# A change to a kernel

A Trainium2 kernel in Tile. Each change is traced through the code before it is run; then its result is given, and at the end why.

## The inputs

From the reference program:

~~~python
D_MODEL = 1024
BATCH = 1
SEQ = 512
DEPTH = 2
HEAD_DIM = 64
SWA_HEADS = 6
SWA_KV_HEADS = 2
SWA_GROUP = SWA_HEADS // SWA_KV_HEADS
SWA_WINDOW = 128
DIL_WINDOWS = (128, 512, 2048)
DIL_RATES = (1, 4, 16)
DIL_GROUPS = 3
DIL_HEADS_PER_GROUP = 2
DIL_HEADS = DIL_GROUPS * DIL_HEADS_PER_GROUP
MEM_HEADS = 4
MEM_LEN = 256
N_BUCKETS = 32
MAX_DISTANCE = 2048
SELF_HEADS = SWA_HEADS + DIL_HEADS
FFN_DIM = 2816
BLOCK = 128
N_BRANCH = 3
N_SANDWICH = 6
EPS = 1e-6
A_Q = SWA_HEADS * HEAD_DIM
A_KV = SWA_KV_HEADS * HEAD_DIM
B_W = DIL_HEADS * HEAD_DIM
C_W = MEM_HEADS * HEAD_DIM
P_IN = A_Q + 2 * A_KV + 3 * B_W + C_W
kernel_name = "hybrid_swa_dilated_memory_macaron_block"
_drawn_inputs = setup_inputs
def setup_inputs(seed: int = 0) -> dict:
    key = jax.random.key(seed)
    ks = jax.random.split(key, 20)
    f32 = jnp.float32
    def nrm(k, shape, fan_in):
        return jax.random.normal(k, shape, f32) * (fan_in ** -0.5)
    return {
        "x": jax.random.normal(ks[0], (BATCH, SEQ, D_MODEL), f32),
        "mem": jax.random.normal(ks[1], (BATCH, MEM_LEN, D_MODEL), f32),
        "rel_bias": 0.5 * jax.random.normal(ks[2], (N_BUCKETS, SELF_HEADS), f32),
        "norm_gain": 1.0 + 0.05 * jax.random.normal(ks[3], (DEPTH, N_SANDWICH, D_MODEL), f32),
        "mem_norm_gain": 1.0 + 0.05 * jax.random.normal(ks[4], (DEPTH, D_MODEL), f32),
        "w_ffn1_in": nrm(ks[5], (DEPTH, D_MODEL, 2 * FFN_DIM), D_MODEL),
        "w_ffn1_out": nrm(ks[6], (DEPTH, FFN_DIM, D_MODEL), FFN_DIM),
        "w_in": nrm(ks[7], (DEPTH, D_MODEL, P_IN), D_MODEL),
        "sinks": 0.5 * jax.random.normal(ks[8], (DEPTH, SWA_HEADS), f32),
        "w_mem_kv": nrm(ks[9], (DEPTH, D_MODEL, 2 * C_W), D_MODEL),
        "w_gate": nrm(ks[10], (DEPTH, D_MODEL, N_BRANCH * D_MODEL), D_MODEL),
        "b_gate": 0.01 * jax.random.normal(ks[11], (DEPTH, N_BRANCH, D_MODEL), f32),
        "w_br_a": nrm(ks[12], (DEPTH, A_Q, D_MODEL), A_Q),
        "w_br_b": nrm(ks[13], (DEPTH, B_W, D_MODEL), B_W),
        "w_br_c": nrm(ks[14], (DEPTH, C_W, D_MODEL), C_W),
        "w_o": nrm(ks[15], (DEPTH, D_MODEL, D_MODEL), D_MODEL),
        "w_ffn2_in": nrm(ks[16], (DEPTH, D_MODEL, 2 * FFN_DIM), D_MODEL),
        "w_ffn2_out": nrm(ks[17], (DEPTH, FFN_DIM, D_MODEL), FFN_DIM),
    }
def setup_inputs(seed=0):
    import zlib
    import numpy as np
    out = dict(_drawn_inputs(seed))
    spreads = {}
    factors = {'sinks': 5.46, 'b_gate': 8.0}
    for name, (base, spread) in spreads.items():
        noise = np.random.default_rng([zlib.crc32(name.encode()), seed]).standard_normal(out[name].shape)
        drawn = base * np.exp(spread * noise) if base else spread * noise
        out[name] = __import__('jax').numpy.asarray(drawn.astype(out[name].dtype))
    for name, factor in factors.items():
        out[name] = (out[name] * factor).astype(out[name].dtype)
    return out
~~~

## The kernel

This version passes the check below. Parts that the changes do not touch are left out, as marked.

~~~python
import heapq
from contextlib import ExitStack, contextmanager
import concourse.bass as bass
import concourse.tile as tile
from concourse import mybir
from concourse._compat import with_exitstack
F32 = mybir.dt.float32
F32R = mybir.dt.float32r
AF = mybir.ActivationFunctionType
ALU = mybir.AluOpType
PSUM = bass.MemoryType.PSUM
P = 128
S = 512
HF = 256
KD = 8
DEPTH = 2
EPS = 1e-6
N_BIG, N_RAW, N_WH, N_WL = 63, 7, 4, 4
AHEAD = 300
# ... lines 20 to 24 left out
N_OH = 1084
class Plan:
    ENGINES = ("tensor", "vector", "scalar", "gpsimd", "sync")
    class _Engine:
        def __init__(self, plan, name):
            self._plan, self._name = plan, name
        def __getattr__(self, op):
            return lambda *a, **k: self._plan._record(self._name, op, a, k)
    class _Pool:
        def __init__(self, plan, pool, bufs, turns):
            self.plan, self.pool, self.bufs, self.turns = plan, pool, bufs, turns
        def tile(self, shape, dtype, name, tag="t", bufs=None):
            kw = {} if bufs is None else {"bufs": bufs}
            t = self.pool.tile(shape, dtype, tag=tag, name=name, **kw)
            home = (self.pool.name if hasattr(self.pool, "name") else id(self.pool), tag)
            self.plan.home[t.tensor.name] = home
            self.plan.slots[home] = bufs or self.bufs
            self.plan.turns[home] = self.turns
            return t
    def __init__(self, tc, ctx):
# ... lines 45 to 51 stand in the diff
        kw = {"space": space} if space is not None else {}
        return Plan._Pool(self, self.ctx.enter_context(self.tc.tile_pool(name=name, bufs=bufs, **kw)), bufs, turns)
    @contextmanager
    def ranked(self, delta):
        at = self.rank
# ... lines 57 to 62 stand in the diff
        yield
        self.also = set()
    @staticmethod
    def _box(ap):
        dims = [tuple(d) for d in ap.ap]
# ... lines 68 to 76 left out
        for _, c in list(ap.ap)[1:]:
            n *= c
        return n
    def _record(self, engine, op, a, k):
# ... lines 81 to 87 left out
        preds, tiles = set(self.also), set()
        for group, write in ((ins, False), (outs, True)):
            for ap in group:
                if ap.tensor.name not in self.home:
                    continue
                name, p0, p1, f0, f1 = self._box(ap)
# ... lines 94 to 106 left out
        self.ops.append((engine, op, a, k, cost, preds, [t for t in tiles if t in self.home], self.rank))
# ... lines 108 to 131 left out
    def run(self):
# ... lines 133 to 136 left out
        uses, first, last = {}, {}, {}
        for i, (_, _, _, _, _, preds, tiles, rank) in enumerate(ops):
# ... lines 139 to 145 left out
        queue, place = {}, {}
# ... lines 147 to 185 left out
        while len(order) < n:
# ... lines 187 to 224 left out
            while events and events[0][0] <= now:
                _, kind, i = heapq.heappop(events)
# ... lines 227 to 243 left out
def trunk(ctx, tc, xT, memT, rel, gains, mgains, sinks, bgate, w1i, w1o, wz, wkv, wg, wbr, wo, w2i, w2o,
# ... lines 245 to 248 left out
    big = pool("big", N_BIG)
    raw = pool("raw", N_RAW, turns=True)
    whp = pool("whp", N_WH, turns=True)
    wlp = pool("wlp", N_WL, turns=True)
    scr = pool("scr", 10)
    sml = pool("sml", 4)
    mmp = pool("mmp", 4, PSUM, turns=True)
    scp = pool("scp", 2, PSUM, turns=True)
    ptp = pool("ptp", 1, PSUM, turns=True)
    op = pool("op", 1, PSUM, turns=True)
    dram = pool("dram", 1, bass.MemoryType.DRAM)
    def bank(pool_, name):
        return pool_.tile([P, 512], F32, tag="b", name=name)
# ... lines 262 to 269 stand in the diff
    nc.vector.memset(ones, 1.0)
    warm = const.tile([P, 1], F32, tag="warm", name="warm")
    nc.scalar.activation(warm, ones, AF.Silu)
    mhalf = const.tile([P, 8], F32, tag="mhalf", name="mhalf")
    nc.vector.memset(mhalf, -0.5)
    mg = const.tile([P, DEPTH * KD], F32, tag="mg", name="mg")
# ... lines 276 to 284 left out
    def gcol(l, n, f):
        c = (l * 6 + n) * KD + f
        return gt[:, c:c + 1]
    def parts2(r, n, nm):
        h = whp.tile([P, 1024], F32R, tag="wh", name="wh_" + nm)
        lo = wlp.tile([P, 1024], F32R, tag="wl", name="wl_" + nm)
        nc.scalar.copy(h[:, :n], r[:, :n])
        nc.vector.tensor_tensor(lo[:, :n], r[:, :n], h[:, :n].bitcast(F32), op=ALU.subtract)
        return h, lo
    def load(src, nm):
# ... lines 295 to 301 stand in the diff
                nc.sync.dma_start(r[:, :kk * n].rearrange("p (k n) -> p k n", n=n), src[:, k0:k0 + kk])
                h, lo = parts2(r, kk * n, f"{nm}_{k0}")
                res += [(h[:, k * n:(k + 1) * n], lo[:, k * n:(k + 1) * n]) for k in range(kk)]
        return res
    class Block:
        def __init__(self, src, c0, c, nm):
            self.src, self.c0, self.c, self.nm, self.raws = src, c0, c, nm, {}
        def raw(self, i, j):
            if (i, j) not in self.raws:
                n = self.c * 256
                r = raw.tile([P, 1024], F32, tag="raw", name=f"raw{i}{j}_{self.nm}")
                nc.sync.dma_start(r[:, :n], self.src[2 * i + j, :, self.c0 * 256:self.c0 * 256 + n])
                self.raws[i, j] = r
            return self.raws[i, j]
        def sum(self, a, b, op, nm):
            n = self.c * 256
            s = raw.tile([P, 1024], F32, tag="raw", name=f"{nm}_{self.nm}")
            nc.gpsimd.tensor_tensor(s[:, :n], a[:, :n], b[:, :n], op=op)
            return s
        def parts(self, r, nm):
            return parts2(r, self.c * 256, f"{nm}_{self.nm}")
    def at(w, p, b):
# ... lines 324 to 330 stand in the diff
        t1, t3, t2, t4 = ta[:, :HF], ta[:, HF:], tb[:, :HF], tb[:, HF:]
        nc.gpsimd.tensor_tensor(t1, b12, b11, op=ALU.subtract)
        nc.gpsimd.tensor_tensor(t2, b22, t1, op=ALU.subtract)
        nc.gpsimd.tensor_tensor(t3, b22, b12, op=ALU.subtract)
        nc.gpsimd.tensor_tensor(t4, b21, t2, op=ALU.subtract)
        f = {}
        def two(src, keys, n):
            h = big.tile([P, S], F32R, tag="b", name=f"fh_{keys[0]}{nm}")
            if n == HF:
                hh, hl = h[:, :HF], h[:, HF:]
            else:
                hh, hl = h, big.tile([P, S], F32R, tag="b", name=f"fl_{keys[0]}{nm}")
            nc.scalar.copy(hh, src)
# ... lines 344 to 351 stand in the diff
    def product(bk, w, pairs, key, first):
        for p, f in enumerate(pairs):
            for b in range(2):
                dst = bk[:, b * HF:(b + 1) * HF]
                wh, wl = at(w, p, b)
                xh, xl = f[key]
                end = p == len(pairs) - 1 and b == 1
                nc.tensor.matmul(dst, wh, xh, start=first and p == 0 and b == 0, stop=False, skip_group_check=not first)
# ... lines 360 to 366 stand in the diff
            w7 = blk.parts(s3, "s3")
            s1 = blk.sum(blk.raw(1, 0), blk.raw(1, 1), ALU.add, "s1")
            w5 = blk.parts(s1, "s1")
            s2 = blk.sum(s1, a11, ALU.subtract, "s2")
            w6 = blk.parts(s2, "s2")
            w2 = blk.parts(blk.raw(0, 1), "a12")
            w4 = blk.parts(blk.raw(1, 1), "a22")
            s4 = blk.sum(blk.raw(0, 1), s2, ALU.subtract, "s4")
            w3 = blk.parts(s4, "s4")
        A, D = bank(mmp, "A" + nm), bank(mmp, "D" + nm)
        C, B = bank(mmp, "C" + nm), bank(mmp, "B" + nm)
# ... lines 378 to 384 left out
        nc.vector.tensor_tensor(fg, fg, C, op=ALU.add)
# ... lines 386 to 394 left out
    def split(src, nm):
        h = big.tile([P, S], F32R, tag="b", name="h_" + nm)
        lo = big.tile([P, S], F32R, tag="b", name="l_" + nm)
        nc.scalar.copy(h, src)
        nc.vector.tensor_tensor(lo, src, h.bitcast(F32), op=ALU.subtract)
        return h, lo
    def mm3(dst, w, wc, x, tok, first, last):
        wh, wl = w
        xh, xl = x
        nc.tensor.matmul(dst, wh[:, wc], xh[:, tok], start=first, stop=False)
        nc.tensor.matmul(dst, wh[:, wc], xl[:, tok], start=False, stop=False)
        nc.tensor.matmul(dst, wl[:, wc], xh[:, tok], start=False, stop=last)
    ALL = slice(0, S)
    HALVES = (slice(0, HF), slice(HF, S))
    def cols(j):
        return slice(j * P, (j + 1) * P)
    def group(specs, xs, tok, kouter, nm):
        n = tok.stop - tok.start
        per = 512 // n if kouter else 1
        res = []
        for i in range(len(specs)):
            if i % per == 0:
                b = bank(mmp, f"{nm}{i}")
            res.append(b[:, i % per * n:(i % per + 1) * n])
        K = len(xs)
        if kouter:
            order = [(k, i) for k in range(K) for i in range(len(specs))]
        else:
            order = [(k, i) for i in range(len(specs)) for k in range(K)]
        for k, i in order:
            w, j = specs[i]
            mm3(res[i], w[k], cols(j), xs[k], tok, k == 0 and i % per == 0, k == K - 1 and i % per == per - 1)
        return res
    def rstd_cols(accs, n, nm):
        c = n // P
        st = bank(ptp, "st_" + nm)
        for i in range(c):
            for j, a in enumerate(accs):
                nc.tensor.matmul(st[:, i:i + 1], a[:, i * P:(i + 1) * P], ones, start=j == 0,
                                 stop=j == len(accs) - 1)
        v = sml.tile([P, 4], F32, tag="var", name="var_" + nm)
        nc.vector.tensor_scalar(v[:, :c], st[:, :c], 1.0 / (KD * P), EPS, op0=ALU.mult, op1=ALU.add)
# ... lines 437 to 570 stand in the diff
                nc.scalar.activation(s, A[:, :HF], AF.Silu)
                nc.vector.tensor_tensor(u[0][:, HALVES[0]], A[:, HF:], s, op=ALU.mult)
            def others(i, half, x, y):
                t = x if (i, half) == (1, 1) else big.tile([P, S], F32, tag="b", name="c")
                nc.vector.tensor_tensor(t, x, y, op=ALU.add)
                nc.scalar.activation(t[:, :HF], t[:, :HF], AF.Silu)
                nc.vector.tensor_tensor(u[i][:, HALVES[half]], t[:, :HF], t[:, HF:], op=ALU.mult)
            quarters(blk, h.pairs, f"{g}{nm}", c11, others)
            return u
        def take(s, key, src, first):
            if first:
                acc[s][key] = big.tile([P, S], F32, tag="b", name=f"{key}{s}{nm}")
# ... lines 583 to 585 left out
        def weights(blk, keys, have):
            res = {}
            for key in keys:
# ... lines 589 to 594 left out
                if key == "s4":
                    have["s4"] = blk.sum(blk.raw(0, 1), have["s2"], ALU.subtract, "s4")
                src = have[key] if key[0] == "s" else blk.raw(int(key[1]) - 1, int(key[2]) - 1)
                res[key] = blk.parts(src, key)
            return res
        def out_chunk(ci, pairs):
            c0, cn = CHUNKS[ci]
# ... lines 602 to 608 stand in the diff
                take(s, "E", A, first)
                product(D, w["s3"], pairs, "t3", True)
                take(s, "F", D, first)
                product(C, w["s1"], pairs, "t1", True)
                take(s, "F", C, False)
                product(B, w["s2"], pairs, "t2", True)
                take(s, "E", B, False)
                product(A, w["a12"], pairs, "b21", False)
                take(s, "A", A, first)
                product(D, w["a22"], pairs, "t4", False)
                take(s, "D", D, first)
                product(C, w["s4"], pairs, "b22", False)
# ... lines 621 to 632 stand in the diff
                product(A, w["a11"], pairs, "b11", True)
                take(s, "E", A, False)
                product(D, w["s3"], pairs, "t3", True)
                take(s, "F", D, False)
                product(B, w["s2"], pairs, "t2", True)
                take(s, "E", B, False)
                nc.vector.tensor_tensor(acc[s]["D"], acc[s]["D"], acc[s]["E"], op=ALU.add)
                for key in "FC":
                    nc.gpsimd.tensor_tensor(acc[s][key], acc[s][key], acc[s]["E"], op=ALU.add)
                product(A, w["a12"], pairs, "b21", False)
# ... lines 643 to 675 stand in the diff
                u = gated(g)
                pairs.append(combine(u[0], u[1], f"u{g}{nm}"))
                if g == 1 and aside is not None:
                    aside()
            if ci < len(CHUNKS) - 1:
                out_chunk(ci, pairs)
# ... lines 682 to 709 stand in the diff
        t = scr.tile([P, HF], F32, tag="s", name=f"mem{f}{nm}")
        nc.sync.dma_start(t, memT[f * P:(f + 1) * P, :])
        return t
# ... lines 713 to 719 stand in the diff
        nc.scalar.copy(Rm, b[:, :HF])
    def memory(l):
        hs = []
        with nc.ranked(-AHEAD):
            for f in range(KD):
                m = mem_tile(f, f"l{l}")
                t = big.tile([P, 2, HF], F32R, tag="b", name=f"mh{f}{l}")
# ... lines 727 to 731 left out
        kc = big.tile([P, 2, HF], F32, tag="b", name=f"kc{l}")
# ... lines 733 to 739 left out
        for j in range(2):
            p = b[:, j * HF:(j + 1) * HF]
            for k in range(KD):
                mm3(p, hs[k], cols(j), w[k], slice(0, HF), k == 0, k == KD - 1)
            nc.scalar.activation(vc[:, j], p, AF.Copy, scale=rm[:, j:j + 1])
        return kc, vc
    bt = dram.tile([5, P, S], F32, tag="bt", name="bt")
# ... lines 747 to 783 stand in the diff
            nc.sync.dma_start(t, bt[i])
            BT.append(t)
        def z_at(nme, half):
            rate = {"qb1": 4, "kb1": 4, "vb1": 4, "qb2": 16, "kb2": 16, "vb2": 16}.get(nme, 1)
            if nme not in Z:
                Z[nme] = big.tile([P, S], F32, tag="b", name=f"{nme}{nm}")
            if rate == 1:
                return Z[nme][:, HALVES[half]], lambda v: v
# ... lines 792 to 804 stand in the diff
                    o, v = z_at(names[2 * b], 0)
                    nc.scalar.copy(o, v(A[:, b * HF:(b + 1) * HF]))
            def others(i, half, x, y):
                for b in range(2):
                    o, v = z_at(names[2 * b + i], half)
                    c = slice(b * HF, (b + 1) * HF)
                    nc.vector.tensor_tensor(o, v(x[:, c]), v(y[:, c]), op=ALU.add)
            quarters(Block(wz[l, u], 0, 4, f"z{u}{nm}"), h.pairs, f"z{u}{nm}", c11, others)
# ... lines 813 to 819 left out
        def soft(nblk, src, bias, scol, name):
            mx = sml.tile([P, 4], F32, tag="mx", name="mx" + name, bufs=6)
            for i, (sp, w) in enumerate(src):
                if bias is not None:
                    s = scr.tile([P, 256], F32, tag="s", name="s" + name)
                    nc.vector.tensor_tensor_reduce(out=s[:, :w], in0=sp, in1=bias[:, bias.shape[1] - w:],
                                                   scale=1.0, scalar=-3e38, op0=ALU.add, op1=ALU.max,
# ... lines 827 to 830 left out
            nm_ = sml.tile([P, 4], F32, tag="nm", name="nm" + name, bufs=6)
# ... lines 832 to 856 left out
        def parts(g):
            return slice(64 * g, 64 * g + 64), slice(64 - 64 * g, 128 - 64 * g)
# ... lines 859 to 959 left out
        def attend_dil(V):
# ... lines 961 to 993 left out
            lo = sml.tile([P, 4, 2], F32, tag="lo", name="lo" + nm)
# ... lines 995 to 1007 left out
            for gi in range(3):
# ... lines 1009 to 1011 left out
                    lhs = sml.tile([P, 2, 64], F32, tag="fl", name=f"fl{gi}{i}{nm}")
# ... lines 1013 to 1015 left out
                ob = big.tile([P, S], F32, tag="b", name=f"obn{gi}{nm}")
                rate = (1, 4, 16)[gi]
                if rate == 1:
                    nc.vector.tensor_tensor(ob, t, b, op=ALU.mult)
                else:
                    nc.vector.tensor_tensor(ob.rearrange("p (i r) -> p r i", r=rate),
                                            t.rearrange("p (r i) -> p r i", r=rate),
# ... lines 1023 to 1031 stand in the diff
        z_group(3, ["vb1", "qb2", "kb2", "vb2"])
        vb = [token_major(f"vb{i}") for i in range(3)]
        attend_dil(vb)
        last_exp = [i for i, o in enumerate(nc.ops) if o[1] == "activation" and o[2][2] == AF.Exp]
        G, M = {}, []
        order = [("a", 0), ("a", 1), ("a", 2), ("b", 0), ("b", 1), ("b", 2), ("c", 0), ("c", 1)]
        spans = {0: (0, 3), 1: (3, 6), 2: (6, 8)}
        def gates(u):
            blocks = [divmod(2 * u + b, 3) for b in range(2)]
# ... lines 1041 to 1062 left out
        def merge(fp):
            w = load(wbr[l, fp], f"br{fp}{nm}")
            for j in range(2):
                f = 2 * fp + j
                acc = None
                for br in (2, 0, 1):
# ... lines 1069 to 1072 left out
                    if acc is None:
                        acc = t
                    else:
                        nc.gpsimd.tensor_tensor(acc, acc, t, op=ALU.add)
                M.append(acc)
        for u in range(6):
            gates(u)
# ... lines 1080 to 1111 stand in the diff
          450, 609, 825, 1117, 1513]
def _constants():
    import numpy as np
    p = np.arange(P)[:, None]
    x = np.arange(P)[None, :]
    cs = np.zeros((P, C_N), np.float32)
    cs[:, C_ID:C_ID + P] = p == x
# ... lines 1119 to 1126 left out
    oh = np.zeros((33, N_OH), np.float32)
# ... lines 1128 to 1136 left out
def kernel(**inputs):
# ... lines 1138 to 1141 left out
    L = DEPTH
    cs, oh = _constants()
# ... lines 1144 to 1152 left out
    wi = a["w_in"].reshape(L, 8, P, 2048)
    qa = wi[..., :384].reshape(L, 8, P, 2, 3, 64).transpose(0, 1, 2, 4, 3, 5).reshape(L, 8, P, 3, P)
    rest = wi[..., 384:].reshape(L, 8, P, 13, P)
    ka, va, qb, kb, vb, qc = (rest[:, :, :, i:j] for i, j in ((0, 1), (1, 2), (2, 5), (5, 8), (8, 11), (11, 13)))
    order = [qc, qa, ka, va, qb[:, :, :, 0:1], kb[:, :, :, 0:1], vb[:, :, :, 0:1], qb[:, :, :, 1:2],
             kb[:, :, :, 1:2], vb[:, :, :, 1:2], qb[:, :, :, 2:3], kb[:, :, :, 2:3], vb[:, :, :, 2:3]]
    wz = quarters(np.concatenate(order, axis=3), 4)
# ... lines 1160 to 1183 left out
    for name, v in arrays.items():
        v = np.ascontiguousarray(v)
        ins[f"in_{name}"] = v
        args.append(nc.dram_tensor(f"in_{name}", v.shape, mybir.dt.from_np(v.dtype), kind="ExternalInput").ap())
    args.append(nc.dram_tensor("out_xT", (1024, S), F32, kind="ExternalOutput").ap())
# ... lines 1189 to 1192 left out
~~~

## The check

Each version is built for the chip and then run in the instruction-level simulator with its race detector on. The run must end, and the outputs must be finite and agree with the reference within bounds. A version can fail by a data race, a semaphore race, a deadlock, NaN or inf, wrong values, a read of memory that it has not written, or a refusal by the build. The simulator fills memory that was never written with NaN and refuses most reads of bytes that still belong to an earlier tile. Tile gives a tile its slot at its first write; tiles of one tag take their slots in the order in which the code first writes them, while other ready work may be reordered; a deadlock over slots is found when the kernel is built. The race detector takes semaphore waits and drains, with what follows from them, as order. Queue order serves between TensorE's matmuls and transposes, except in the row-tile case below; on another engine it does not order a compute instruction's write after an earlier compute instruction's read, whatever the distance. It also counts as data races, when nothing orders them, two engines on one PSUM bank and 32-partition quadrant, reads included; two matmuls from different row tiles of one tiling mode into one bank and quadrant; and two Pool instructions in which different Q7 cores both read or both write the same 16 partitions, the cores being counted from each operand's start partition. A wait on an engine's compute instruction covers its earlier compute instructions. Most reads of SBUF or PSUM bytes last written under another tensor's name are refused, padding included.

## Change 1, to the kernel above

~~~diff
--- before.py
+++ after.py
@@ -45,7 +45,7 @@
         self.tc, self.ctx = tc, ctx
         self.ops, self.hist = [], {}
         self.home, self.slots, self.turns = {}, {}, {}
-        self.rank, self.also = 0, set()
+        self.rank, self.low, self.also = 0, -1 << 30, set()
         for e in self.ENGINES:
             setattr(self, e, Plan._Engine(self, e))
     def pool(self, name, bufs, space=None, turns=False):
@@ -57,6 +57,12 @@
         self.rank = at + delta
         yield
         self.rank = at
+    @contextmanager
+    def ahead(self, delta):
+        at = self.rank
+        self.rank = max(at + delta, self.low)
+        yield
+        self.low, self.rank = self.rank, at
     @contextmanager
     def behind(self, ops):
         self.also = set(ops)
@@ -262,8 +268,15 @@
     gt = const.tile([P, DEPTH * 6 * KD], F32, tag="gt", name="gt")
     with nc.ranked(-2 * AHEAD):
         nc.sync.dma_start(gt, gains)
-    X = [None] * KD
-    spilled = [xT[f * P:(f + 1) * P, :] for f in range(KD)]
+    X = [[None] * 4 for _ in range(2)]
+    def granule(dr, half, m):
+        v = dr.rearrange("(s b i p) n -> s i p b n", s=2, b=2, i=2, p=P)
+        return v[m // 2, m % 2][:, :, half * HF:(half + 1) * HF]
+    def blocks(t):
+        return t.rearrange("p (b n) -> p b n", n=HF)
+    spilled = [[(granule(xT, half, m), True) for m in range(4)] for half in range(2)]
+    def place(f):
+        return 2 * (f // 4) + f % 2, slice(f % 4 // 2 * HF, f % 4 // 2 * HF + HF)
     cs = const.tile([P, C_N], F32, tag="cs", name="cs")
     ident = cs[:, C_ID:C_ID + P]
     ones = const.tile([P, 1], F32, tag="ones", name="ones")
@@ -295,7 +308,7 @@
         kt, n = src.shape[1:]
         step = 1024 // n
         res = []
-        with nc.ranked(-AHEAD):
+        with nc.ahead(-AHEAD):
             for k0 in range(0, kt, step):
                 kk = min(step, kt - k0)
                 r = raw.tile([P, 1024], F32, tag="raw", name=f"raw_{nm}_{k0}")
@@ -324,7 +337,7 @@
         c = slice((2 * p + b) * P, (2 * p + b + 1) * P)
         return w[0][:, c], w[1][:, c]
     FACTORS = ("b11", "b21", "b22", "t1", "t2", "t3", "t4")
-    def combine(u0, u1, nm):
+    def combine(u0, u1, nm, own=True):
         b11, b12, b21, b22 = u0[:, :HF], u0[:, HF:], u1[:, :HF], u1[:, HF:]
         ta = big.tile([P, S], F32, tag="b", name="ta_" + nm)
         tb = big.tile([P, S], F32, tag="b", name="tb_" + nm)
@@ -344,8 +357,9 @@
             nc.vector.tensor_tensor(hl, src, hh.bitcast(F32), op=ALU.subtract)
             for i, key in enumerate(keys):
                 f[key] = (hh[:, i * HF:(i + 1) * HF], hl[:, i * HF:(i + 1) * HF])
-        two(u0[:, :HF], ["b11"], HF)
-        two(u1, ["b21", "b22"], S)
+        if own:
+            two(u0[:, :HF], ["b11"], HF)
+            two(u1, ["b21", "b22"], S)
         two(ta, ["t1", "t3"], S)
         two(tb, ["t2", "t4"], S)
         return f
@@ -360,7 +374,7 @@
                 nc.tensor.matmul(dst, wh, xl, start=False, stop=False, skip_group_check=not first)
                 nc.tensor.matmul(dst, wl, xh, start=False, stop=end, skip_group_check=not first)
     def quarters(blk, pairs, nm, c11, others):
-        with nc.ranked(-AHEAD):
+        with nc.ahead(-AHEAD):
             a11 = blk.raw(0, 0)
             w1 = blk.parts(a11, "a11")
             s3 = blk.sum(a11, blk.raw(1, 0), ALU.subtract, "s3")
@@ -437,134 +451,152 @@
         r = sml.tile([P, 4], F32, tag="rstd", name="rstd_" + nm)
         nc.gpsimd.tensor_tensor(r[:, :c], v[:, :c], mhalf[:, :c], op=ALU.pow)
         return r
-    def rows(colv, c, nm):
-        b = bank(scp, "row_" + nm)
+    def rows(colv, c, nm, pool_=scp):
+        b = bank(pool_, "row_" + nm)
         for i in range(c):
             nc.tensor.matmul(b[:, i * P:(i + 1) * P], colv[:, i:i + 1].to_broadcast([P, P]), ident,
                              start=True, stop=True)
         return b
-    def square(src, nm):
-        q = scr.tile([P, HF], F32, tag="s", name="sq_" + nm)
-        nc.scalar.activation(q, src, AF.Square)
-        return q
-    def load_x(halves=False):
-        for f in range(KD):
-            X[f] = big.tile([P, S], F32, tag="b", name=f"x{f}")
-            for tok in (HALVES if halves else (ALL,)):
-                nc.sync.dma_start(X[f][:, tok], spilled[f][:, tok])
-    def spill(nm):
-        for f in range(KD):
-            t = dram.tile([P, S], F32, tag=f"xs{f}{nm}", name=f"xs{f}{nm}")
-            nc.sync.dma_start(t, X[f])
-            spilled[f] = t
-    def sumsq(acc, src, nm, eng=None):
-        q = square(src, nm)
-        if acc is not None:
-            (eng or nc.gpsimd).tensor_tensor(q, acc, q, op=ALU.add)
-        return q
+    def load_x(half):
+        for m in range(4):
+            X[half][m] = big.tile([P, S], F32, tag="b", name=f"x{half}{m}")
+            src, is_input = spilled[half][m]
+            nc.sync.dma_start(blocks(X[half][m]) if is_input else X[half][m], src)
+    def spill(half, nm):
+        for m in range(4):
+            t = dram.tile([P, S], F32, tag=f"xs{half}{m}{nm}", name=f"xs{half}{m}{nm}")
+            nc.sync.dma_start(t, X[half][m])
+            spilled[half][m] = (t, False)
+    def stat(tiles, nm, pool_):
+        q = []
+        for t in tiles:
+            q.append(big.tile([P, S], F32, tag="b", name="sq" + nm))
+            nc.scalar.activation(q[-1], t, AF.Square)
+            if len(q) == 2 or len(q) == 3:
+                nc.gpsimd.tensor_tensor(q[0], q[0], q[-1], op=ALU.add)
+        nc.vector.tensor_tensor(q[0], q[0], q[3], op=ALU.add)
+        return rows(rstd_cols([q[0][:, :HF], q[0][:, HF:]], HF, nm), 2, nm, pool_)
     class Hs:
-        pass
-    def new_h(nm):
-        h = Hs()
-        h.t = [(big.tile([P, S], F32R, tag="b", name=f"hh{k}_{nm}"),
-                big.tile([P, S], F32R, tag="b", name=f"hl{k}_{nm}")) for k in range(KD)]
-        h.R = big.tile([P, S], F32, tag="b", name="R_" + nm)
+        def __init__(self, nm):
+            self.nm = nm
+            self.u, self.hi, self.lo = {}, {}, {}
+        def parts(self, k, half):
+            m, c = place(k)
+            key = m // 2, half, m % 2
+            return self.hi[key][:, c], self.lo[key][:, c]
+        def half(self, half, R, l, n):
+            for m in range(4):
+                key = m // 2, half, m % 2
+                nm = f"{m}{half}{self.nm}"
+                u = self.u[key] = big.tile([P, S], F32, tag="b", name="hn" + nm)
+                hi = self.hi[key] = big.tile([P, S], F32R, tag="b", name="hh" + nm)
+                lo = self.lo[key] = big.tile([P, S], F32R, tag="b", name="hl" + nm)
+                for b in range(2):
+                    c = slice(b * HF, b * HF + HF)
+                    f = m // 2 * 4 + 2 * b + m % 2
+                    nc.vector.scalar_tensor_tensor(u[:, c], X[half][m][:, c], gcol(l, n, f), R[:, :HF], op0=ALU.mult, op1=ALU.mult)
+                nc.scalar.copy(hi, u)
+                nc.vector.tensor_tensor(lo, u, hi.bitcast(F32), op=ALU.subtract)
+        def finish(self):
+            self.pairs = [None] * 4
+            for i in range(2):
+                b11, b12, b21, b22 = (self.u[key + (i,)] for key in ((0, 0), (0, 1), (1, 0), (1, 1)))
+                t = {x: big.tile([P, S], F32, tag="b", name=f"{x}{i}{self.nm}") for x in ("t1", "t2", "t3", "t4")}
+                nc.gpsimd.tensor_tensor(t["t1"], b12, b11, op=ALU.subtract)
+                nc.gpsimd.tensor_tensor(t["t3"], b22, b12, op=ALU.subtract)
+                nc.gpsimd.tensor_tensor(t["t2"], b22, t["t1"], op=ALU.subtract)
+                nc.gpsimd.tensor_tensor(t["t4"], b21, t["t2"], op=ALU.subtract)
+                for p in (i, 2 + i):
+                    self.pairs[p] = dict(b11=self.parts(p, 0), b21=self.parts(p + 4, 0), b22=self.parts(p + 4, 1))
+                for x in ("t3", "t1", "t2", "t4"):
+                    hi = big.tile([P, S], F32R, tag="b", name=f"fh{x}{i}{self.nm}")
+                    lo = big.tile([P, S], F32R, tag="b", name=f"fl{x}{i}{self.nm}")
+                    nc.scalar.copy(hi, t[x])
+                    nc.vector.tensor_tensor(lo, t[x], hi.bitcast(F32), op=ALU.subtract)
+                    for p in (i, 2 + i):
+                        c = place(p)[1]
+                        self.pairs[p][x] = (hi[:, c], lo[:, c])
+    def next_h(l, n, nm, update, blk, first=None, filler=None):
+        h = Hs(nm)
+        for half in range(2):
+            if update is not None:
+                update(half)
+            h.half(half, stat(X[half], f"q{half}{nm}", op), l, n)
+            if update is not None:
+                spill(half, nm)
+            if half == 0:
+                if filler is not None:
+                    h.extra = filler()
+                h.w = (first or direct_weights)(blk)
+        h.finish()
         return h
-    def pre_tile(h, f, tok, l, n):
-        hh, hl = h.t[f]
-        g = gcol(l, n, f)
-        nc.scalar.activation(hh[:, tok], X[f][:, tok], AF.Copy, scale=g)
-        nc.vector.scalar_tensor_tensor(hl[:, tok], X[f][:, tok], g, hh[:, tok].bitcast(F32),
-                                       op0=ALU.mult, op1=ALU.subtract)
-    def pre_stat(h, tok, nm):
-        acc = None
-        for f in range(KD):
-            acc = sumsq(acc, X[f][:, tok], nm)
-        b = rows(rstd_cols([acc], HF, nm), 2, nm)
-        nc.scalar.copy(h.R[:, tok], b[:, :HF])
-    def factors(h, l, n, nm):
-        h.pairs = []
-        for p in range(4):
-            u = []
+    def direct_weights(blk, delta=0):
+        with nc.ahead(delta or -100):
             for j in range(2):
-                k = p + 4 * j
-                t = big.tile([P, S], F32, tag="b", name=f"hn{k}{nm}")
-                nc.vector.scalar_tensor_tensor(t, X[k], gcol(l, n, k), h.R, op0=ALU.mult, op1=ALU.mult)
-                u.append(t)
-            h.pairs.append(combine(u[0], u[1], f"h{p}{nm}"))
-    def next_h(l, n, nm, update):
-        h = new_h(nm)
-        for tok in HALVES:
-            for f in range(KD):
-                update(f, tok)
-                pre_tile(h, f, tok, l, n)
-        for i, tok in enumerate(HALVES):
-            pre_stat(h, tok, f"q{i}{nm}")
-        factors(h, l, n, nm)
-        spill(nm)
-        return h
-    def post_tile(y, b, f, tok, l, n, side=None):
-        t = scr.tile([P, HF], F32, tag="s", name="upd")
-        nc.vector.scalar_tensor_tensor(t, y, gcol(l, n, f), b[:, :HF], op0=ALU.mult, op1=ALU.mult)
-        (side or nc.vector).tensor_tensor(X[f][:, tok], X[f][:, tok], t, op=ALU.add)
+                for i in range(2):
+                    blk.raw(i, j)
+        with nc.ahead(delta):
+            return {(i, j): blk.parts(blk.raw(i, j), f"a{i}{j}") for j in range(2) for i in range(2)}
+    def post_half(y, R, half, l, n):
+        for m in range(4):
+            t = big.tile([P, S], F32, tag="b", name="upd")
+            for b in range(2):
+                c = slice(b * HF, b * HF + HF)
+                f = m // 2 * 4 + 2 * b + m % 2
+                nc.vector.scalar_tensor_tensor(t[:, c], y(half, m)[:, c], gcol(l, n, f), R[:, :HF], op0=ALU.mult, op1=ALU.mult)
+            nc.vector.tensor_tensor(X[half][m], X[half][m], t, op=ALU.add)
     def finish_stage(y, rs, l, n, nxt, nm):
         if nxt is not None:
-            def update(f, tok):
-                i = HALVES.index(tok)
-                post_tile(y(f, i), rs[i], f, tok, l, n)
-            return next_h(nxt[0], nxt[1], nm, update)
-        for i, tok in enumerate(HALVES):
-            for f in range(KD):
-                post_tile(y(f, i), rs[i], f, tok, l, n, nc.gpsimd if f % 2 else None)
-                nc.sync.dma_start(out[f * P:(f + 1) * P, tok], X[f][:, tok])
-    def direct(h, blk, nm, evict, start=None):
+            return next_h(nxt[0], nxt[1], nm, lambda half: post_half(y, rs[half], half, l, n), *nxt[2:])
+        for half in range(2):
+            post_half(y, rs[half], half, l, n)
+            for m in range(4):
+                nc.sync.dma_start(granule(out, half, m), blocks(X[half][m]))
+    def first_weights(blk):
         w = {}
-        with nc.ranked(-AHEAD):
-            for j in range(2):
-                if start is None:
-                    for i in range(2):
-                        w[i, j] = blk.parts(blk.raw(i, j), f"a{i}{j}")
-                else:
-                    for i in range(2):
-                        w[i, j] = (whp.tile([P, 1024], F32R, tag="wh", name=f"wh{i}{j}_{nm}"),
-                                   wlp.tile([P, 1024], F32R, tag="wl", name=f"wl{i}{j}_{nm}"))
-                        blk.raws[i, j] = raw.tile([P, 1024], F32, tag="raw", name=f"raw{i}{j}_{nm}")
-                    for q in range(2):
-                        for i in range(2):
-                            c = slice(q * S, q * S + S)
-                            r, (wh, wl) = blk.raws[i, j], w[i, j]
-                            nc.sync.dma_start(r[:, c], blk.src[2 * i + j, :, c])
-                            nc.scalar.copy(wh[:, c], r[:, c])
-                            nc.vector.tensor_tensor(wl[:, c], r[:, c], wh[:, c].bitcast(F32), op=ALU.subtract)
-                            start(4 * j + 2 * q + i)
+        for j in range(2):
+            for i in range(2):
+                w[i, j] = (whp.tile([P, 1024], F32R, tag="wh", name=f"wh{i}{j}_{blk.nm}"),
+                           wlp.tile([P, 1024], F32R, tag="wl", name=f"wl{i}{j}_{blk.nm}"))
+                blk.raws[i, j] = raw.tile([P, 1024], F32, tag="raw", name=f"raw{i}{j}_{blk.nm}")
+            for q in range(2):
+                for i in range(2):
+                    c = slice(q * S, q * S + S)
+                    r, (wh, wl) = blk.raws[i, j], w[i, j]
+                    with nc.ahead(-AHEAD):
+                        nc.sync.dma_start(r[:, c], blk.src[2 * i + j, :, c])
+                    with nc.ahead(0):
+                        nc.scalar.copy(wh[:, c], r[:, c])
+                        nc.vector.tensor_tensor(wl[:, c], r[:, c], wh[:, c].bitcast(F32), op=ALU.subtract)
+            if j == 0:
+                nc.sync.dma_start(cs, cst)
+                load_x(1)
+        return w
+    def direct(h, w, nm, evict):
         for t, tok in enumerate(HALVES):
             banks = [bank(mmp, f"{nm}{t}{b}") for b in range(2)]
             for k in range(KD):
                 for b in range(2):
                     for i in range(2):
                         wh, wl = at(w[i, k // 4], k % 4, b)
-                        xh, xl = h.t[k]
+                        xh, xl = h.parts(k, t)
                         dst = banks[b][:, i * HF:(i + 1) * HF]
-                        nc.tensor.matmul(dst, wh, xh[:, tok], start=k == 0 and i == 0, stop=False)
-                        nc.tensor.matmul(dst, wh, xl[:, tok], start=False, stop=False)
-                        nc.tensor.matmul(dst, wl, xh[:, tok], start=False, stop=k == KD - 1 and i == 1)
-            evict(tok, banks)
-    def ffn(l, h, wi, wout, n_post, nxt, nm, aside=None, start=None):
+                        nc.tensor.matmul(dst, wh, xh, start=k == 0 and i == 0, stop=False)
+                        nc.tensor.matmul(dst, wh, xl, start=False, stop=False)
+                        nc.tensor.matmul(dst, wl, xh, start=False, stop=k == KD - 1 and i == 1)
+            evict(t, banks)
+    def ffn(l, h, wi, wout, n_post, nxt, nm, aside=None):
         acc = [{} for _ in range(2)]
         def gated(g):
             u = [big.tile([P, S], F32, tag="b", name=f"u{g}{i}{nm}") for i in range(2)]
-            blk = Block(wi[l, g], 0, 4, f"i{g}{nm}")
-            if g == 0:
-                def evict(tok, banks):
-                    R = h.R[:, tok]
+            blk = Block(wi[l, g], 0, 4, f"i{g}{nm}") if g else None
+            if g < 2:
+                def evict(half, banks):
                     s = big.tile([P, 2, HF], F32, tag="b", name="s")
-                    nc.vector.tensor_tensor(s, banks[0].rearrange("p (i n) -> p i n", n=HF),
-                                            R[:, None, :].to_broadcast([P, 2, HF]), op=ALU.mult)
-                    nc.scalar.activation(s, s, AF.Silu)
-                    nc.gpsimd.tensor_tensor(s, s, R[:, None, :].to_broadcast([P, 2, HF]), op=ALU.mult)
+                    nc.scalar.activation(s, blocks(banks[0]), AF.Silu)
                     for i in range(2):
-                        nc.vector.tensor_tensor(u[i][:, tok], banks[1][:, i * HF:(i + 1) * HF], s[:, i], op=ALU.mult)
-                direct(h, blk, f"d{nm}", evict, start)
+                        nc.vector.tensor_tensor(u[i][:, HALVES[half]], banks[1][:, i * HF:(i + 1) * HF], s[:, i], op=ALU.mult)
+                direct(h, h.w if g == 0 else direct_weights(blk, -AHEAD), f"d{g}{nm}", evict)
                 return u
             def c11(A):
                 s = scr.tile([P, HF], F32, tag="s", name="silu")
@@ -602,7 +634,7 @@
             first = ci == 0
             for s in range(2):
                 blk = Block(wout[l, s], c0, cn, f"o{ci}{s}{nm}")
-                with nc.ranked(-AHEAD):
+                with nc.ahead(-AHEAD):
                     w = weights(blk, ("a11", "s3", "s1", "s2", "a12", "a22", "s4"), {})
                 A, D, C, B = (bank(mmp, f"{x}{ci}{s}{nm}") for x in "ADCB")
                 product(A, w["a11"], pairs, "b11", True)
@@ -621,12 +653,14 @@
                 take(s, "C", C, first)
         def out_last(ci, pairs):
             c0, cn = CHUNKS[ci]
-            load_x_ahead()
+            with nc.ranked(-AHEAD):
+                load_x(0)
+                load_x(1)
             blks, have, Cs = [], [{}, {}], []
             for s in range(2):
                 blk = Block(wout[l, s], c0, cn, f"o{ci}{s}{nm}")
                 blks.append(blk)
-                with nc.ranked(-AHEAD):
+                with nc.ahead(-AHEAD):
                     w = weights(blk, ("a11", "s3", "s2", "a12", "a22"), have[s])
                     have[s]["s4"] = blk.sum(blk.raw(0, 1), have[s]["s2"], ALU.subtract, "s4")
                 A, D, B = (bank(mmp, f"{x}{ci}{s}{nm}") for x in "ADB")
@@ -643,33 +677,19 @@
                 take(s, "A", A, False)
                 product(D, w["a22"], pairs, "t4", False)
                 take(s, "D", D, False)
-            rs = [stat("AD", 0)]
+            rs = [stat([acc[s][x] for s in range(2) for x in "AD"], f"p0{nm}", scp)]
             for s in range(2):
-                with nc.ranked(-AHEAD):
+                with nc.ahead(-AHEAD):
                     w = {k: blks[s].parts(have[s][k], k) for k in ("s1", "s4")}
                 C = bank(mmp, f"C{ci}{s}{nm}")
                 product(C, w["s1"], pairs, "t1", True)
                 take(s, "F", C, False)
                 product(C, w["s4"], pairs, "b22", False)
                 take(s, "C", C, False)
-            rs.append(stat("CF", 1))
+            rs.append(stat([acc[s][x] for s in range(2) for x in "FC"], f"p1{nm}", scp))
             return rs
-        def load_x_ahead():
-            with nc.ranked(-AHEAD):
-                load_x()
-        def stat(keys, half):
-            q = None
-            for n, (key, s) in enumerate((k, s) for s in range(2) for k in keys):
-                t = big.tile([P, S], F32, tag="b", name=f"sq{key}{s}{nm}")
-                nc.scalar.activation(t, acc[s][key], AF.Square)
-                if q is None:
-                    q = t
-                else:
-                    (nc.vector if n == 3 else nc.gpsimd).tensor_tensor(q, q, t, op=ALU.add)
-            return rows(rstd_cols([q[:, :HF], q[:, HF:]], HF, f"p{half}{nm}"), 2, f"p{half}{nm}")
-        def y(f, half):
-            s, b, i = f // 4, f // 2 % 2, f % 2
-            return acc[s][(("A", "C"), ("D", "F"))[i][half]][:, b * HF:(b + 1) * HF]
+        def y(half, m):
+            return acc[m // 2][(("A", "C"), ("D", "F"))[m % 2][half]]
         for ci, (g0, gn) in enumerate(CHUNKS):
             pairs = []
             for g in range(g0, g0 + gn):
@@ -682,28 +702,9 @@
             else:
                 rs = out_last(ci, pairs)
         return finish_stage(y, rs, l, n_post, nxt, nm)
-    h = new_h("s")
     with nc.ranked(-2 * AHEAD):
-        for f in range(KD):
-            X[f] = big.tile([P, S], F32, tag="b", name=f"x{f}")
-        for f in range(4):
-            nc.sync.dma_start(X[f][:, HALVES[0]], spilled[f][:, HALVES[0]])
-    def start(i):
-        if i == 0:
-            for f in range(4, KD):
-                nc.sync.dma_start(X[f][:, HALVES[0]], spilled[f][:, HALVES[0]])
-        if i == 4:
-            nc.sync.dma_start(cs, cst)
-        if i == 7:
-            for f in range(KD):
-                nc.sync.dma_start(X[f][:, HALVES[1]], spilled[f][:, HALVES[1]])
-        pre_tile(h, i, HALVES[0], 0, 0)
-        if i == 7:
-            pre_stat(h, HALVES[0], "s0")
-            for f in range(KD):
-                pre_tile(h, f, HALVES[1], 0, 0)
-            pre_stat(h, HALVES[1], "s1")
-            factors(h, 0, 0, "s")
+        load_x(0)
+    h = next_h(0, 0, "s", None, Block(w1i[0, 0], 0, 4, "i0A0"), first_weights)
     Rm = const.tile([P, HF], F32, tag="Rm", name="Rm")
     rm = const.tile([P, 2], F32, tag="rm", name="rm")
     def mem_tile(f, nm):
@@ -713,7 +714,12 @@
     def mem_norm():
         acc = None
         for f in range(KD):
-            acc = sumsq(acc, mem_tile(f, "n"), "m")
+            t = mem_tile(f, "n")
+            q = scr.tile([P, HF], F32, tag="s", name="sq_m")
+            nc.scalar.activation(q, t, AF.Square)
+            if acc is not None:
+                nc.gpsimd.tensor_tensor(q, acc, q, op=ALU.add)
+            acc = q
         r = rstd_cols([acc], HF, "m")
         nc.vector.tensor_copy(rm, r[:, :2])
         b = rows(r, 2, "m")
@@ -747,37 +753,37 @@
     def tables():
         tb = scr.tile([33, 12], F32, tag="tb", name="tb", bufs=1)
         nc.vector.memset(tb, 1.0)
-        nc.gpsimd.dma_start(tb[:32], rel)
+        nc.sync.dma_start(tb[:32], rel)
         vec = dram.tile([12, 384], F32, tag="vec", name="vec")
         for i, (o, n, h0, nh) in enumerate(((O_A, NA, 0, 6), (O_B0, NA, 6, 2), (O_B1, NB1, 8, 2),
                                             (O_B2, NB2, 10, 2))):
             oh = big.tile([P, S], F32, tag="b", name=f"oh{i}")
-            nc.gpsimd.dma_start(oh[:33, :n], oneh[:, o:o + n])
+            nc.sync.dma_start(oh[:33, :n], oneh[:, o:o + n])
             p = bank(scp, f"vec{i}")
             nc.tensor.matmul(p[:nh, :n], tb[:, h0:h0 + nh], oh[:33, :n], start=True, stop=True)
             v = big.tile([P, S], F32, tag="b", name=f"vec{i}")
             nc.vector.tensor_copy(v[:nh, :n], p[:nh, :n])
-            nc.gpsimd.dma_start(vec[h0:h0 + nh, :n], v[:nh, :n])
+            nc.sync.dma_start(vec[h0:h0 + nh, :n], v[:nh, :n])
         for hd in range(12):
             w = 256 if hd < 8 else P
             bf = big.tile([P, S], F32, tag="b", name=f"bf{hd}")
             if hd < 10:
                 src = bass.AP(tensor=vec.tensor, offset=vec.offset + hd * 384, ap=[[1, P], [1, w]])
-                nc.gpsimd.dma_start(bf[:, :w], src)
+                nc.sync.dma_start(bf[:, :w], src)
             else:
                 nc.vector.memset(bf[:, :w], NEG)
                 src = bass.AP(tensor=vec.tensor, offset=vec.offset + hd * 384, ap=[[1, 32], [1, 32]])
                 for q in range(4):
-                    nc.gpsimd.dma_start(bf[32 * q:32 * q + 32, 32 * (3 - q):32 * (4 - q)], src)
+                    nc.sync.dma_start(bf[32 * q:32 * q + 32, 32 * (3 - q):32 * (4 - q)], src)
             p = bank(scp, f"b{hd}")
             nc.tensor.matmul(p[:, :w], cs[:, C_J:C_J + P], bf[:, :w], start=True, stop=True)
             t = scr.tile([P, 256], F32, tag="s", name=f"bias{hd}")
             nc.scalar.copy(t[:, :w], p[:, :w])
             pair, at = (hd % 3, hd // 3 * 256) if hd < 6 else (3, (hd - 6) * 256) if hd < 8 else (4, (hd - 8) * P)
-            nc.gpsimd.dma_start(bt[pair, :, at:at + w], t[:, :w])
+            nc.sync.dma_start(bt[pair, :, at:at + w], t[:, :w])
     def mix(l, h, nm):
         Z = {}
-        kc, VC = memory(l)
+        kc, VC = h.extra
         BT = []
         for i in range(5):
             t = big.tile([P, S], F32, tag="b", name=f"bias{i}{nm}")
@@ -792,13 +798,14 @@
             n = HF // rate
             return (Z[nme].rearrange("p (r i) -> p r i", r=rate)[:, :, half * n:(half + 1) * n],
                     lambda v: v.rearrange("p (i r) -> p r i", r=rate))
-        def z_first(names):
-            def evict(tok, banks):
+        def z_direct(u, names):
+            def evict(half, banks):
                 for b in range(2):
                     for i in range(2):
-                        o, v = z_at(names[2 * b + i], HALVES.index(tok))
-                        nc.vector.tensor_tensor(o, v(banks[b][:, i * HF:(i + 1) * HF]), v(h.R[:, tok]), op=ALU.mult)
-            direct(h, Block(wz[l, 0], 0, 4, f"z0{nm}"), f"z0{nm}", evict)
+                        o, v = z_at(names[2 * b + i], half)
+                        nc.scalar.copy(o, v(banks[b][:, i * HF:(i + 1) * HF]))
+            w = direct_weights(Block(wz[l, u], 0, 4, f"z{u}{nm}"), -AHEAD) if u else h.w
+            direct(h, w, f"z{u}{nm}", evict)
         def z_group(u, names):
             def c11(A):
                 for b in range(2):
@@ -1023,9 +1030,9 @@
                                             b.rearrange("p (i r) -> p r i", r=rate), op=ALU.mult)
                 OT["b", gi] = split(ob, f"ob{gi}{nm}")
         KC = [stack_k(kc[:, j], HF, f"c{j}{nm}") for j in range(2)]
-        z_first(["qc0", "qc1", "qa0", "qa1"])
+        z_direct(0, ["qc0", "qc1", "qa0", "qa1"])
         attend_mem()
-        z_group(1, ["qa2", "ka", "va", "qb0"])
+        z_direct(1, ["qa2", "ka", "va", "qb0"])
         va = token_major("va")
         attend_swa(va)
         z_group(2, ["kb0", "vb0", "qb1", "kb1"])
@@ -1080,32 +1087,33 @@
             for fp in {1: (0,), 2: (1,), 4: (2,), 5: (3,)}.get(u, ()):
                 merge(fp)
         MH = [split(m, f"m{f}{nm}") for f, m in enumerate(M)]
-        Y = [big.tile([P, S], F32, tag="b", name=f"ym{f}{nm}") for f in range(KD)]
-        def finish(f, tok, p):
-            nc.scalar.copy(Y[f][:, tok], p)
-        accs = [None, None]
+        Y = [[big.tile([P, S], F32, tag="b", name=f"ym{half}{m}{nm}") for m in range(4)] for half in range(2)]
         w = load(wo[l, 0], f"wo0{nm}")
         for j, p in enumerate(group([(w, j) for j in range(4)], MH, ALL, False, f"yo{nm}")):
-            finish(j, ALL, p)
-            for i, tok in enumerate(HALVES):
-                accs[i] = sumsq(accs[i], Y[j][:, tok], nm)
+            m, c = place(j)
+            for half in range(2):
+                nc.scalar.copy(Y[half][m][:, c], p[:, HALVES[half]])
         w = load(wo[l, 1], f"wo1{nm}")
         with nc.ranked(-AHEAD):
-            load_x()
+            load_x(0)
+            load_x(1)
         rs = []
-        for i, tok in enumerate(HALVES):
-            for j, p in enumerate(group([(w, j) for j in range(4)], MH, tok, False, f"y{i}{nm}")):
-                finish(4 + j, tok, p)
-                accs[i] = sumsq(accs[i], Y[4 + j][:, tok], nm, nc.vector if j == 3 else None)
-            rs.append(rows(rstd_cols([accs[i]], HF, f"p{i}{nm}"), 2, f"p{i}{nm}"))
-        return finish_stage(lambda f, i: Y[f][:, HALVES[i]], rs, l, 3, (l, 4), "w" + nm)
+        for half, tok in enumerate(HALVES):
+            for i in range(2):
+                b = bank(mmp, f"y{half}{i}{nm}")
+                for j in (i, 2 + i):
+                    for k in range(KD):
+                        mm3(b[:, place(j)[1]], w[k], cols(j), MH[k], tok, k == 0, k == KD - 1)
+                nc.scalar.copy(Y[half][2 + i], b)
+            rs.append(stat(Y[half], f"p{half}{nm}", scp))
+        return finish_stage(lambda half, m: Y[half][m], rs, l, 3, (l, 4, Block(w2i[l, 0], 0, 4, f"i0B{l}")), "w" + nm)
     def aside():
         mem_norm()
         tables()
     for l in range(DEPTH):
-        h = ffn(l, h, w1i, w1o, 1, (l, 2), f"A{l}", aside if l == 0 else None, start if l == 0 else None)
+        h = ffn(l, h, w1i, w1o, 1, (l, 2, Block(wz[l, 0], 0, 4, f"z0M{l}"), None, lambda l=l: memory(l)), f"A{l}", aside if l == 0 else None)
         h = mix(l, h, f"M{l}")
-        nxt = (l + 1, 0) if l + 1 < DEPTH else None
+        nxt = (l + 1, 0, Block(w1i[l + 1, 0], 0, 4, f"i0A{l + 1}")) if l + 1 < DEPTH else None
         h = ffn(l, h, w2i, w2o, 5, nxt, f"B{l}")
     nc.run()
 _EDGES = [0, 1, 2, 3, 4, 5, 6, 7, 8, 9, 10, 11, 12, 13, 14, 15, 16, 22, 30, 40, 54, 73, 99, 134, 182, 246, 332,
~~~

### Trace

1. The diff, hunk by hunk.
   - `Plan` gains `low` and `ahead(delta)`, a rank floor that never goes backwards.
   - `X` becomes two halves of four tiles. `granule`, `blocks` and `place` are new, and `spilled` holds (source, flag) pairs.
   - `load` and `quarters` use `ahead`. `combine` gains `own`.
   - `rows` takes a pool. `load_x`, `spill` and `stat` work on a half. `Hs` now holds normalised `u`, `hi`, `lo`.
   - `next_h` replaces `new_h`, `pre_tile`, `pre_stat` and `factors`. `direct_weights`, `first_weights` and `post_half` are new.
   - `direct` takes weights and halves. `gated` goes direct for g 0 and 1.
   - `out_last` and `y` are re-indexed.
   - The opening block with `start(i)` is replaced by `load_x(0)` and one `next_h` call.
   - `mem_norm` is inlined, and the `tables` DMAs move from gpsimd to sync.
   - `mix` takes `h.extra`, `z_direct` serves u 0 and 1, `Y` is re-tiled, and the `ffn` calls carry Blocks and a filler.

2. Index maps. Does `place` agree with `granule`? The rearrange `(s b i p)` gives f = 4s + 2b + i, and tile m = 2s + i.
   - f=0: m=0, columns 0:256. f=3: m=1, columns 256:512. f=6: m=2, columns 256:512. `place` returns the same values.
   - In `Hs.half`, `f = m // 2 * 4 + 2 * b + m % 2` gives m=3, b=1, f=7, which is also the same.
   - The input load writes `blocks(X)` [128,2,256] from a [128,2,256] source. The spilled copy is [128,512] both ways.
   
   The maps agree.

3. Factors. The old pair p took k=p and k=p+4, with b11 and b12 the two token halves. The new keys (0,0,i), (0,1,i), (1,0,i), (1,1,i) are b11, b12, b21, b22.
   - For p=2, i=0, `place(2)` is tile 0, columns 256:512. `parts(6, 0)` is key (1,0,0), with the same columns.
   - t1, t3, t2 and t4 use the same subtractions as `combine`.
   
   The values are unchanged, with R already folded in. `evict` therefore needs no R, and it drops it.

4. Direct evictions. `banks[0]` holds the gate for i=0,1 and `banks[1]` the up part. `blocks(banks[0])` is [128,2,256], the shape of `s`. The ScalarE reads of PSUM write SBUF, which is legal. `z_direct` applies the same view `v` to its input; the names for u=1 (`qa2`, `ka`, `va`, `qb0`) all have rate 1. Nothing disagrees.

5. The `Y` matmuls. For half 0, i=0, one bank takes j=0 in columns 0:256 and then j=2 in columns 256:512, each with `k == 0` as start. The second start clears the written bits of the whole bank. By then j=0 has finished k=7, and the Trainium skill's PSUM page says that only bits are cleared, not data. The copy goes to `Y[half][2 + i]`, where f=4 and f=6 belong. The sums survive.

6. Slots in `big`, 63 in all. After `finish`, the live tiles are hi 8, lo 8 and factors 16, so 32. The old form kept 16 + 1 + 28 = 45.
   - Around half 1 there can be `acc` 4, `X` 4, squares 4, u/hi/lo 24, memory tiles 8, and kc and VC 2, making 46.
   - The scheduling loop that places these is left out, but these counts give no sign of a shortage.

7. PSUM turns. The two `rs` rows take both `scp` slots until `post_half` has read them. The new rows in `next_h` go to `op`, one slot, released after `h.half` for that half. Half 1 takes it next. No half-0 read depends on half 1, so no cycle appears. `memory`'s bank line is left out.

8. The opening. Who writes each thing that the first `next_h` reads? `h = next_h(0, 0, "s", None, Block(...), first_weights)`, trip half=0:
   - `update` is None.
   - `stat(X[0], "q0s", op)` runs. `X[0]` was written by `load_x(0)`, and `gt` by the early DMA.
   - `rstd_cols` reads `ones` (memset above), and `mhalf` (memset above).
   - `rows` executes `nc.tensor.matmul(b[:, i * P:(i + 1) * P], colv..., ident, start=True, stop=True)` for i=0 and i=1. `ident` is `cs[:, C_ID:C_ID + P]`, 128 columns of `cs`.

   Where are those bytes written?

9. The only printed write of `cs` in the new version is `nc.sync.dma_start(cs, cst)` inside `first_weights`, under `if j == 0`. `next_h` calls it as `h.w = (first or direct_weights)(blk)` within `if half == 0`, after the line `h.half(half, stat(...), l, n)`. The recorded order is therefore: squares of half 0, variance, two matmuls reading `ident`, the half's scaling, and only then the DMA into `cs`.
   - The removed code had the opposite order: `if i == 4: nc.sync.dma_start(cs, cst)`, with `pre_stat` only at `i == 7`.
   - Trip half=1 is fine: its `rows` comes after the DMA.

10. Can the plan's reordering put the DMA first? `_record` collects `preds` from reads and writes that touch the same box as they are recorded. A read recorded before any write of `cs` finds no writer to wait for. The later write has that read before it in history and can only be ordered after it, if related at all. A rank does not turn a later write into the source of an earlier read. The body of the history update is partly left out, but nothing printed rewrites the order. Lines 276 to 284 are also left out; the passing code loaded `cs` in `start(4)`, and that line was moved here, which speaks against a second load there.

11. Consequence. `cs` is a const tile whose slot comes at its first write. The two matmuls name it with no write before them, so they either meet never-written bytes (NaN in the simulator) or are refused for the same reason. The refusal comes before any NaN reaches an output.

12. The rest, briefly. `load_x(1)` is inside `first_weights` before half 1's `stat`, so `X[1]` is written in time. `filler` runs in stage A, after `aside` has produced `Rm`, `rm` and the tables. The `tables` DMAs on sync carry ordinary fp32 copies, which HWDGE supports.

13. Weighing. The index maps, factors, banks and tile counts hold up. The certain fault is the first `rows` of half 0 reading `ident` before `cs` is loaded. It occurs in the opening stage and does not depend on the schedule. The forecast is a read of memory not yet written, with a small remainder for an unseen earlier load of `cs`.

Verdict before the run: it reads memory that it has not written, or goes out of bounds (chance of passing: 8 in 100).

### Result

The version read memory that it had not written, or went out of bounds.

~~~text
RuntimeError: Attempt to read data for sbuf tensor cs_91 (id: 7) accessed memory that's uninitialized
~~~

## Trying a fix

Steps 8 to 11 found this fault: the uninitialized tensor `cs_91` (id: 7) is `cs`, read through `ident` by half 0's `rows` before `first_weights` records its load. A load of `cs` must be recorded before the first `rows` of the opening `next_h`; one before that call serves every later reader.

~~~diff
--- before.py
+++ after.py
@@ -570,5 +570,4 @@
                         nc.vector.tensor_tensor(wl[:, c], r[:, c], wh[:, c].bitcast(F32), op=ALU.subtract)
             if j == 0:
-                nc.sync.dma_start(cs, cst)
                 load_x(1)
         return w
@@ -705,4 +704,5 @@
     with nc.ranked(-2 * AHEAD):
         load_x(0)
+        nc.sync.dma_start(cs, cst)
     h = next_h(0, 0, "s", None, Block(w1i[0, 0], 0, 4, "i0A0"), first_weights)
     Rm = const.tile([P, HF], F32, tag="Rm", name="Rm")
~~~

With the load recorded ahead of `stat`, both matmuls that read `ident` find a writer and wait for it. The load is only moved, so no tile or slot is added. The remaining risk is a second fault hidden behind this first-stage stop: a slot deadlock would already have shown at the build, but a later race or wrong value in the rewritten stages could still appear. Chance of passing: 82 in 100.

The patched version passed the check.

The run confirms that recording the load before `next_h` cures the fault; the patched version was not run on a chip. It gives up only the load's later place, behind the first weight loads: it now stands at the raised rank of `load_x(0)`. A line just before `load_x(0)` would also do. That a deadlock "would already have shown at the build" holds for the failing version's order; the patch moves a load, so its own build had to show it.

## Why change 1 failed

The deciding rule is that a read recorded before any write of its bytes has no producer to wait for; it comes from the code's order, and the message confirms it. Before the change, `start` recorded the load at `i == 4` and `pre_stat` only at `i == 7`.

A chip would be harmed too (not run): per the code, the matmul would multiply by whatever SBUF held instead of the identity, so the normalisation of half 0 would be wrong.

The trace in hindsight. The forecast before the run was right, and by the real cause. Step 9 decided it, by setting the order of `next_h` against the place of the `cs` DMA and against the removed `start(i)`. Steps 8 and 10 supplied the reader and the reason that rank cannot help.

Step 6 rested partly on the unprinted scheduling loop, step 7 left `memory`'s bank open, and step 10 leaned on left-out lines. The message settles that no earlier load had filled the bytes of `cs` that were read, and the patched version's pass shows that neither slots nor banks hid a second fault. Step 11 left NaN or refusal open; it was a refusal. Step 1 has one slip, which decided nothing: `mem_norm` is not inlined but stays a function that `aside` calls, and it is the body of the removed `sumsq` and `square` that is written out in it.

To carry over. When an opening sequence is folded into a general helper and a constant's load moves into a callback, list each reader of that constant inside the helper, views such as `ident` included, and check that the load is recorded before the first of them.
